# A change to a kernel

A Trainium2 kernel in Tile for eight cores. Each change is traced through the code before it is run; then its result is given, and at the end why.

## The inputs

From the reference program:

~~~python
D_MODEL = 2048
BATCH = 1
SEQ = 512
DEPTH = 2
N_MIXERS = 2
N_SSD_LAYERS = (DEPTH + 1) // 2
N_SB_LAYERS = DEPTH // 2
PLE_DIM = 256
SSD_EXPAND = 2
SSD_D_INNER = SSD_EXPAND * D_MODEL
SSD_HEAD_DIM = 64
SSD_N_HEADS = SSD_D_INNER // SSD_HEAD_DIM
SSD_N_GROUPS = 8
SSD_HEADS_PER_GROUP = SSD_N_HEADS // SSD_N_GROUPS
SSD_D_STATE = 128
SSD_D_CONV = 4
SSD_CHUNK = 128
SSD_CONV_DIM = SSD_D_INNER + 2 * SSD_N_GROUPS * SSD_D_STATE
SSD_IN_DIM = SSD_D_INNER + SSD_CONV_DIM + SSD_N_HEADS
SB_HEAD_DIM = 128
SB_N_HEADS = D_MODEL // SB_HEAD_DIM
SB_WIDTH = SB_N_HEADS * SB_HEAD_DIM
SB_QBLOCK = 128
NORM_EPS = 1e-6
GATED_NORM_EPS = 1e-5
kernel_name = "ssd_stickbreaking_interleaved_ple"
_drawn_inputs = setup_float32
def setup_float32(seed: int = 0) -> dict:
    key = jax.random.key(0)
    ks = jax.random.split(key, 24)
    f32 = jnp.float32
    nrm = lambda k, shape, sc: jax.random.normal(k, shape, f32) * sc
    dt0 = jnp.exp(jax.random.uniform(ks[7], (N_SSD_LAYERS, SSD_N_HEADS), f32)
                  * (math.log(0.1) - math.log(0.001)) + math.log(0.001))
    return {
        "x": nrm(ks[0], (BATCH, SEQ, D_MODEL), 1.0),
        "p": nrm(ks[1], (DEPTH, BATCH, SEQ, PLE_DIM), 1.0),
        "norm_w": 1.0 + nrm(ks[2], (DEPTH, D_MODEL), 0.02),
        "ssd_in_w": nrm(ks[3], (N_SSD_LAYERS, D_MODEL, SSD_IN_DIM), D_MODEL ** -0.5),
        "ssd_conv_w": nrm(ks[4], (N_SSD_LAYERS, SSD_D_CONV, SSD_CONV_DIM), SSD_D_CONV ** -0.5),
        "ssd_conv_b": nrm(ks[5], (N_SSD_LAYERS, SSD_CONV_DIM), 0.02),
        "ssd_dt_bias": dt0 + jnp.log(-jnp.expm1(-dt0)),
        "ssd_a_log": jnp.log(jax.random.uniform(ks[8], (N_SSD_LAYERS, SSD_N_HEADS), f32, 1.0, 16.0)),
        "ssd_d": 1.0 + nrm(ks[9], (N_SSD_LAYERS, SSD_N_HEADS), 0.02),
        "ssd_gnorm_w": 1.0 + nrm(ks[10], (N_SSD_LAYERS, SSD_D_INNER), 0.02),
        "ssd_out_w": nrm(ks[11], (N_SSD_LAYERS, SSD_D_INNER, D_MODEL), SSD_D_INNER ** -0.5),
        "sb_in_w": nrm(ks[12], (N_SB_LAYERS, D_MODEL, 4 * SB_WIDTH), D_MODEL ** -0.5),
        "sb_qn_w": 1.0 + nrm(ks[13], (N_SB_LAYERS, SB_HEAD_DIM), 0.02),
        "sb_kn_w": 1.0 + nrm(ks[14], (N_SB_LAYERS, SB_HEAD_DIM), 0.02),
        "sb_out_w": nrm(ks[15], (N_SB_LAYERS, SB_WIDTH, D_MODEL), SB_WIDTH ** -0.5),
        "ple_norm_w": 1.0 + nrm(ks[16], (DEPTH, D_MODEL), 0.02),
        "ple_gate_w": nrm(ks[17], (DEPTH, D_MODEL, D_MODEL), D_MODEL ** -0.5),
        "ple_proj_w": nrm(ks[18], (DEPTH, PLE_DIM, D_MODEL), 0.5 * PLE_DIM ** -0.5),
    }
def setup_float32(seed=0):
    import zlib
    import numpy as np
    out = dict(_drawn_inputs(seed))
    spreads = {}
    factors = {'ssd_conv_b': 2.789,
     'ssd_d': 5.352,
     'ssd_gnorm_w': 4.082,
     'sb_qn_w': 8.0,
     'sb_kn_w': 8.0,
     'ple_norm_w': 8.0}
    for name, (base, spread) in spreads.items():
        noise = np.random.default_rng([zlib.crc32(name.encode()), seed]).standard_normal(out[name].shape)
        drawn = base * np.exp(spread * noise) if base else spread * noise
        out[name] = __import__('jax').numpy.asarray(drawn.astype(out[name].dtype))
    for name, factor in factors.items():
        out[name] = (out[name] * factor).astype(out[name].dtype)
    return out
def setup_inputs():
    return {k: jnp.asarray(v).astype(jnp.bfloat16) for k, v in setup_float32(0).items()}
~~~

## The kernel

This version passes the check below.

~~~python
from concourse import bass, mybir
from concourse.masks import make_identity
BF = mybir.dt.bfloat16
F32 = mybir.dt.float32
ACT = mybir.ActivationFunctionType
ALU = mybir.AluOpType
GROUPS = [list(range(8))]
NCH = 4
L = 128
D = 2048
KT = 16
EPS = 1e-6
GEPS = 1e-5
ORDER = ""
SPIN = 40
class Queue:
    def __init__(self, steps, engine, name, depend, marks, group=1):
        self.steps, self.engine, self.name, self.group = steps, engine, name, group
        self.depend, self.marks = depend, marks
    def __getattr__(self, fn):
        def call(*args, mark=None, after=None, **kw):
            def go():
                done = getattr(self.engine, fn)(*args, **kw)
                if mark:
                    self.marks[mark] = done
                if after:
                    self.depend(done, self.marks[after])
            self.add(go)
        return call
    def add(self, f):
        last = self.steps[-1] if self.steps else None
        if last is None or last[0] != self.name or len(last[1]) >= self.group:
            last = (self.name, [])
            self.steps.append(last)
        last[1].append(f)
def input_shard_spec():
    ax = ("core_a", "core_b", "hbm")
    return {
        "x": (None, None, ax),
        "norm_w": (None, ax),
        "p": ("core_a", None, ("core_b", "hbm"), None),
        "ssd_dt_bias": (None, ax),
        "ssd_a_log": (None, ax),
        "ssd_d": (None, ax),
        "ssd_gnorm_w": (None, ax),
        "ssd_out_w": (None, None, ax),
        "sb_out_w": (None, None, ax),
        "ple_norm_w": (None, ax),
        "ple_gate_w": (None, None, ax),
        "ple_proj_w": (None, None, ax),
    }
def bc_in(ap, n):
    p, m = ap.shape
    return ap.unsqueeze(2).to_broadcast([p, m, n])
def bc_mid(ap, n):
    p, m = ap.shape
    return ap.unsqueeze(1).to_broadcast([p, n, m])
def kernel(tc, ins, outs):
    nc = tc.nc
    ins = {k: v[tuple(slice(None) for _ in v.shape)] for k, v in ins.items()}
    V, S, P, T, SP = nc.vector, nc.scalar, nc.gpsimd, nc.tensor, nc.sync
    pid_sp = nc.sync.partition_id()
    pid_ac = nc.scalar.partition_id()
    x = ins["x"][0]
    in_w = ins["ssd_in_w"][0]
    sb_w = ins["sb_in_w"][0]
    out = outs[0][0]
    P0_cm = tc.tile_pool(name="keep", bufs=1)
    P0 = P0_cm.__enter__()
    work_cm = tc.tile_pool(name="work", bufs=2)
    work = work_cm.__enter__()
    ps_mm_cm = tc.tile_pool(name="psmm", bufs=4, space=bass.MemoryType.PSUM)
    ps_mm = ps_mm_cm.__enter__()
    ps_tp_cm = tc.tile_pool(name="pstp", bufs=2, space=bass.MemoryType.PSUM)
    ps_tp = ps_tp_cm.__enter__()
    ps_sm_cm = tc.tile_pool(name="pssm", bufs=2, space=bass.MemoryType.PSUM)
    ps_sm = ps_sm_cm.__enter__()
    def mm(shape):
        return ps_mm.tile(shape, F32, name="mm", tag="mm")
    def tpp(shape):
        return ps_tp.tile(shape, BF, name="tp", tag="tp")
    def smp(shape):
        return ps_sm.tile(shape, F32, name="sm", tag="sm")
    def f520(nm):
        return work.tile([128, 520], F32, name=nm, tag="f520", bufs=8)
    def b512(nm):
        return work.tile([128, 512], BF, name=nm, tag="b512", bufs=8)
    def f256(nm):
        return work.tile([128, 256], F32, name=nm, tag="f256", bufs=5)
    def b256(nm):
        return work.tile([128, 256], BF, name=nm, tag="b256", bufs=5)
    def heads(ap):
        return ap.rearrange("p (h d) -> p h d", h=8)
    ygat = [P0.tile([128, 8, 4, L], BF, name=f"ygat{c}") for c in range(NCH)]
    agp = [P0.tile([128, 2, 8, 129], F32, name=f"agp{i}") for i in range(2)]
    agat = [agp[c // 2][:, c % 2] for c in range(NCH)]
    bgat = [P0.tile([128, 8, 129], F32, name=f"bgat{c}")[:] for c in range(NCH)]
    ogat = [ygat[c][:, :, 0:2, :] for c in range(NCH)]
    W_out = P0.tile([128, 32, 256], BF, name="W_out")
    W_pr = P0.tile([128, 4, 256], BF, name="W_pr")
    W_g0 = P0.tile([128, KT, 256], BF, name="W_g0")
    W_x = P0.tile([128, KT, 512], BF, name="W_x")
    W_bc = P0.tile([128, 2, KT, 128], BF, name="W_bc")
    W_z = P0.tile([128, KT, 512], BF, name="W_z")
    W_dt = P0.tile([128, 2, 64], BF, name="W_dt")
    W_vg = W_x
    W_qk = [P0.tile([128, 8, 512], BF, name="W_qk0")[:], W_bc[:].rearrange("p a k c -> p (a k c)").rearrange("p (k c) -> p k c", c=512)]
    wz = W_z[:].rearrange("p k c -> p (k c)").rearrange("p (a k c) -> p a k c", a=2, c=256)
    W_so, W_g1 = wz[:, 0], wz[:, 1]
    h = P0.tile([128, NCH, 256], F32, name="h")
    pgat = h[:].bitcast(BF).rearrange("p c (l f) -> p (c l) f", l=2)
    p_sb = P0.tile([128, 256], BF, name="p_sb")
    dgat = P0.tile([128, 8, 36], F32, name="dgat")
    dsum = P0.tile([128, 36], F32, name="dsum")
    sq4 = P0.tile([128, 4], F32, name="sq4")
    rx4 = P0.tile([128, 4], F32, name="rx4")
    xs = P0.tile([128, NCH, 256], BF, name="xs")
    pph = P0.tile([128, 2 * NCH, 256], BF, name="pph")
    ident = P0.tile([128, 128], BF, name="ident")
    one_bf = P0.tile([1, 128], BF, name="one_bf")
    qk_w = P0.tile([128, 1], F32, name="qk_w")
    U_bf = P0.tile([128, 128], BF, name="U_bf")
    SL_bf = P0.tile([128, 128], BF, name="SL_bf")
    mats = P0.tile([128, 3, 128], F32, name="mats")
    nhalf = P0.tile([128, 8], F32, name="nhalf")
    pad = P0.tile([128, 1], F32, name="pad")
    halfc = P0.tile([128, 1], F32, name="halfc")
    cols = P0.tile([128, 64], F32, name="cols")
    rows24 = P0.tile([128, 24], F32, name="rows24")
    diagD = P0.tile([128, 4, 128], BF, name="diagD")
    rb = P0.tile([128, 512], F32, name="rb")
    xpre = P0.tile([128, 6, 259], BF, name="xpre")
    dec = [heads(f520("dec")[:].bitcast(BF)[:, 0:1024]) for c in range(NCH)]
    stf = P0.tile([128, 512], F32, name="stf")
    stage = P0.tile([40, 128], BF, name="stage")
    nstage = P0.tile([4, 128], BF, name="nstage")
    srow = P0.tile([1, 24], BF, name="srow")
    dt = P0.tile([128, NCH * 8], F32, name="dt")
    adt = P0.tile([128, NCH * 8], F32, name="adt")
    ex = P0.tile([128, 3, NCH * 8], F32, name="ex")
    dv = P0.tile([128, 4, NCH * 8], F32, name="dv")
    ea = P0.tile([128, 8], F32, name="ea")
    kT = P0.tile([128, 2, 512], BF, name="kT")
    vv = P0.tile([128, NCH, 256], BF, name="vv")
    order_cm = tc.manual_schedule()
    order_cm.__enter__()
    sbv = sb_w.rearrange("(k p) (j c) -> p k j c", p=128, j=4)
    cw, cb = ins["ssd_conv_w"][0], ins["ssd_conv_b"]
    NW0, NW1, PN, GN, CW, CB, QN = 0, 2, 4, 8, 12, 36, 42
    def row(c0, n):
        return stage[c0 - 4:c0 - 4 + n, :]
    def depend(late, early):
        tc.add_manual_dep(late.ins, early.ins.name, mybir.DependencyInfo(mybir.DependencyClass.Sync, mybir.DependencyReason.DATA), reason="transfers in order of need")
    def load_x(q, k0, k1):
        return SP.dma_start(
            out=W_x[:, k0:k1, q * 256:(q + 1) * 256],
            in_=in_w[k0 * 128:k1 * 128, bass.ds(pid_sp * 512 + 4096 + q * 256, 256)].rearrange("(k p) c -> p k c", p=128),
        )
    SP.dma_start(out=xs[:], in_=x.rearrange("(c p) f -> p c f", p=128))
    S.dma_start(out=nstage[:], in_=ins["norm_w"].rearrange("l (k p) -> (l k) p", p=128))
    P.dma_start(out=srow[:, 0:8], in_=ins["ssd_dt_bias"])
    P.dma_start(out=srow[:, 8:16], in_=ins["ssd_a_log"])
    P.dma_start(out=srow[:, 16:24], in_=ins["ssd_d"])
    SP.dma_start(out=W_dt[:], in_=in_w[bass.ds(pid_sp * 256, 256), 10240:10304].rearrange("(j p) c -> p j c", p=128))
    load_x(0, 0, 8)
    SP.dma_start(out=row(PN, 4), in_=ins["ple_norm_w"].rearrange("l (k p) -> (l k) p", p=128))
    SP.dma_start(out=row(GN, 4), in_=ins["ssd_gnorm_w"][0].rearrange("(k p) -> k p", p=128))
    for t in range(4):
        S.dma_start(out=row(CW + 4 * t, 4), in_=cw[t, bass.ds(pid_ac * 512, 512)].rearrange("(k p) -> k p", p=128))
    S.dma_start(out=row(CW + 16, 4), in_=cw[:, bass.ds(pid_ac * 128 + 4096, 128)])
    S.dma_start(out=row(CW + 20, 4), in_=cw[:, bass.ds(pid_ac * 128 + 5120, 128)])
    SP.dma_start(out=row(QN, 1), in_=ins["sb_qn_w"])
    SP.dma_start(out=row(QN + 1, 1), in_=ins["sb_kn_w"])
    SP.dma_start(out=row(CB, 4), in_=cb[0, bass.ds(pid_sp * 512, 512)].rearrange("(k p) -> k p", p=128))
    SP.dma_start(out=row(CB + 4, 1), in_=cb[:, bass.ds(pid_sp * 128 + 4096, 128)])
    SP.dma_start(out=row(CB + 5, 1), in_=cb[:, bass.ds(pid_sp * 128 + 5120, 128)])
    load_x(0, 8, 16)
    def load_rest(after):
        depend(load_x(1, 0, 8), after)
        load_x(1, 8, 16)
        for i in range(2):
            SP.dma_start(out=W_bc[:, i], in_=in_w[:, bass.ds(pid_sp * 128 + 8192 + 1024 * i, 128)].rearrange("(k p) c -> p k c", p=128))
        for q in range(2):
            SP.dma_start(
                out=W_z[:, q * 8:(q + 1) * 8, :],
                in_=in_w[q * 1024:(q + 1) * 1024, bass.ds(pid_sp * 512, 512)].rearrange("(k p) c -> p k c", p=128),
            )
        for q in range(4):
            SP.dma_start(
                out=W_out[:, q * 8:(q + 1) * 8, :],
                in_=ins["ssd_out_w"][0, q * 1024:(q + 1) * 1024, :].rearrange("(k p) c -> p k c", p=128),
            )
        SP.dma_start(out=W_pr[:], in_=ins["ple_proj_w"].rearrange("l (k p) c -> p (l k) c", p=128))
        SP.dma_start(out=p_sb[:], in_=ins["p"][0, 0])
        for q in range(2):
            SP.dma_start(out=W_g0[:, q * 8:(q + 1) * 8, :], in_=ins["ple_gate_w"][0, q * 1024:(q + 1) * 1024, :].rearrange("(k p) c -> p k c", p=128))
        for j in range(2):
            SP.dma_start(out=W_qk[0][:, :, j * 256:(j + 1) * 256], in_=sbv[:, 0:8, j, bass.ds(pid_sp * 256, 256)])
    def load_vg():
        for j in range(2):
            SP.dma_start(out=W_vg[:, :, j * 256:(j + 1) * 256], in_=sbv[:, :, 2 + j, bass.ds(pid_sp * 256, 256)])
    def load_k():
        for j in range(2):
            SP.dma_start(out=W_qk[1][:, :, j * 256:(j + 1) * 256], in_=sbv[:, 8:16, j, bass.ds(pid_sp * 256, 256)])
    def load_tail():
        for q in range(2):
            SP.dma_start(out=W_so[:, q * 8:(q + 1) * 8, :], in_=ins["sb_out_w"][0, q * 1024:(q + 1) * 1024, :].rearrange("(k p) c -> p k c", p=128), after=f"mix{2 * q + 1}")
        for q in range(2):
            SP.dma_start(out=W_g1[:, q * 8:(q + 1) * 8, :], in_=ins["ple_gate_w"][1, q * 1024:(q + 1) * 1024, :].rearrange("(k p) c -> p k c", p=128), after=f"ple{2 * q + 1}")
    make_identity(nc, ident[:])
    V.memset(nhalf[:], -0.5)
    V.memset(halfc[:], 0.5)
    V.memset(mats[:], 1.0)
    V.memset(one_bf[:], 1.0)
    V.memset(U_bf[:], 0.0)
    P.affine_select(out=mats[:, 0, :], in_=mats[:, 0, :], pattern=[[1, 128]], compare_op=ALU.is_ge, fill=0.0, base=0, channel_multiplier=-1)
    P.affine_select(out=mats[:, 1, :], in_=mats[:, 1, :], pattern=[[-1, 128]], compare_op=ALU.is_gt, fill=0.0, base=0, channel_multiplier=1)
    tps = tpp([128, 4])
    T.transpose(tps[:], nstage[:], ident[0:4, 0:4])
    V.tensor_copy(cols[:, 0:4], tps[:])
    def tapcol(t, j):
        i = CW + (4 * t + j if j < 4 else 16 + 4 * (j - 4) + t)
        return cols[:, i:i + 1]
    cc_cm = tc.collective(
        replica_groups=GROUPS,
        shared_outs=[t[:] for t in (*ygat, *agp, dgat)] + bgat + [pgat],
        sems=7 * NCH + 2,
    )
    cc = cc_cm.__enter__()
    sems = iter(cc.sems)
    def bcast(dst, src, pat, form="repeat"):
        sem = next(sems)
        def go():
            inc = cc.remote_dma_broadcast_einops(dst, src, remote_sem=sem, **{form: pat})
            cc.wait_inc(sem, inc, acquire=[dst])
        if isinstance(P, Queue):
            P.add(go)
        else:
            go()
    def rstd_of(dst, src, n, scale, eps):
        m = work.tile([128, 8], F32, name="rst", tag="rst", bufs=4)
        V.tensor_scalar(m[:, 0:n], src, scale, eps, op0=ALU.mult, op1=ALU.add)
        P.tensor_tensor(out=dst, in0=m[:, 0:n], in1=nhalf[:, 0:n], op=ALU.pow)
    def send_sq(sq):
        pay = work.tile([128, 129], F32, name="pay", tag="pay", bufs=4)
        junk = b256("junk")
        S.activation(junk[:], sq, ACT.Square, accum_out=pay[:, 128:129])
        return pay
    def send_rows(pay, src, wcol, gat, n=129):
        pt = tpp([128, 2, 128])
        for j in range(2):
            T.transpose(pt[:, j, :], src[:, j * 128:(j + 1) * 128], ident[:])
        V.tensor_tensor(pay[:, 0:128].bitcast(BF).rearrange("p (j t) -> p j t", j=2), pt[:], bc_in(cols[:, wcol:wcol + 2], 128), op=ALU.mult)
        bcast(gat[:, :, 0:n], pay[:, 0:n], "R p f -> S p R f")
    def recv_rstd(c, gat, scale, eps, nm):
        ssum = work.tile([128, 1], F32, name="ssum", tag="ssum")
        V.tensor_reduce(ssum[:], gat[c][:, :, 128:129].rearrange("p r o -> p (r o)"), axis=mybir.AxisListType.X, op=ALU.add)
        r = work.tile([128, 1], F32, name=nm, tag=nm, bufs=4)
        rstd_of(r[:], ssum[:], 1, scale, eps)
        return r
    def hview(gat, c, kk):
        return gat[c][:, kk // 2, (kk % 2) * 64:(kk % 2) * 64 + 64].bitcast(BF)
    dps = smp([128, NCH, 64])
    dpay = f520("dpay")[:, 0:288].rearrange("p (d f) -> p d f", d=8)
    for c in range(NCH):
        pay = work.tile([128, 129], F32, name="pay", tag="pay", bufs=4)
        send_rows(pay, xs[:, c, :], NW0, agat[c], 128)
        for j in range(2):
            T.matmul(dps[:, c, :], lhsT=pay[:, j * 64:(j + 1) * 64].bitcast(BF), rhs=W_dt[:, j, :], start=(j == 0), stop=(j == 1))
    for c in range(NCH):
        junk = b256("junk")
        S.activation(junk[:], xs[:, c, :], ACT.Square, accum_out=sq4[:, c:c + 1])
    V.tensor_copy(dpay[:, :, 0:32].rearrange("p d (c h) -> p d c h", c=NCH), dps[:].rearrange("p c (d h) -> p d c h", d=8))
    V.tensor_copy(dpay[:, :, 32:36], bc_mid(sq4[:], 8))
    bcast(dgat[:], dpay, "R p S f -> S p R f", "rearrange")
    load_rest(P.memset(pad[:], 0.0))
    spp = mm([128, 512])
    for i in range(SPIN):
        T.matmul(spp[:, 0:128], lhsT=U_bf[:], rhs=U_bf[:], start=True, stop=True)
    steps = []
    V, S, P, SP = (Queue(steps, e, n, depend, {}) for e, n in ((V, "V"), (S, "S"), (P, "P"), (SP, "D")))
    T = Queue(steps, T, "T", depend, {}, 4)
    SP.marks = V.marks
    def setup_cols():
        V.tensor_copy(U_bf[:], mats[:, 0, :])
        V.tensor_copy(SL_bf[:], mats[:, 1, :])
        V.memset(xpre[:, :, 0:3], 0.0)
        tps = tpp([128, 40])
        T.transpose(tps[:], stage[:], ident[0:40, 0:40])
        V.tensor_copy(cols[:, 4:44], tps[:])
        V.tensor_scalar(qk_w[:], cols[:, QN:QN + 1], cols[:, QN + 1:QN + 2], 128.0 ** -0.5, op0=ALU.mult, op1=ALU.mult)
        rps = smp([128, 24])
        T.matmul(rps[:], lhsT=one_bf[:], rhs=srow[:], start=True, stop=True)
        V.tensor_copy(rows24[:], rps[:])
        for j in range(4):
            P.tensor_tensor(out=diagD[:, j, :].rearrange("p (a d) -> p a d", a=2), in0=ident[:].rearrange("p (a d) -> p a d", a=2), in1=bc_in(rows24[:, 16 + 2 * j:18 + 2 * j], 64), op=ALU.mult)
    rx = [rx4[:, c:c + 1] for c in range(NCH)]
    def norm_rows():
        V.tensor_reduce(dsum[:], dgat[:].rearrange("p r f -> p f r"), axis=mybir.AxisListType.X, op=ALU.add)
        rstd_of(rx4[:], dsum[:, 32:36], 4, 1.0 / D, EPS)
        dg = f520("dg")[:, 0:512].rearrange("p (c t) -> p c t", c=NCH)
        V.tensor_tensor(dg, bc_mid(ident[:], NCH), bc_in(rx4[:], 128), op=ALU.mult)
        ps = smp([128, 512])
        T.matmul(ps[:], lhsT=mats[:, 2, :], rhs=dg, start=True, stop=True)
        S.activation(rb[:], ps[:], ACT.Copy)
    def decays():
        dv0 = dv[:, 0, :].rearrange("p (c h) -> p c h", c=NCH)
        V.tensor_tensor(dv0, dsum[:, 0:32].rearrange("p (c h) -> p c h", c=NCH), bc_in(rx4[:], 8), op=ALU.mult)
        V.tensor_tensor(dv0, dv0, bc_mid(rows24[:, 0:8], NCH), op=ALU.add)
        S.activation(dv[:, 1, :], dv[:, 0, :], ACT.Abs)
        S.activation(dv[:, 2, :], dv[:, 1, :], ACT.Exp, scale=-1.0)
        S.activation(dv[:, 3, :], dv[:, 2, :], ACT.Ln, bias=1.0)
        S.activation(ea[:], rows24[:, 8:16], ACT.Exp)
        V.scalar_tensor_tensor(dt[:], dv[:, 0, :], 0.0, dv[:, 3, :], op0=ALU.max, op1=ALU.add)
        V.scalar_tensor_tensor(adt[:].rearrange("p (c h) -> p c h", c=NCH), dt[:].rearrange("p (c h) -> p c h", c=NCH), -1.0, bc_mid(ea[:], NCH), op0=ALU.mult, op1=ALU.mult)
    def decay_cols():
        exs = smp([128, 3, NCH * 8])
        for i in range(3):
            T.matmul(exs[:, i, :], lhsT=mats[:, i, :], rhs=adt[:], start=True, stop=True)
        S.activation(ex[:], exs[:], ACT.Exp)
    def decay_mat(c):
        rh = f520("rh")[:].bitcast(BF)[:, 0:1024]
        rh3 = heads(rh)
        P.tensor_tensor(out=rh3, in0=bc_mid(U_bf[:], 8), in1=bc_in(adt[:, c * 8:(c + 1) * 8], 128), op=ALU.mult)
        for q in range(2):
            sg = smp([128, 4, 128])
            T.matmul(sg[:], lhsT=SL_bf[:], rhs=rh3[:, q * 4:(q + 1) * 4, :], start=True, stop=True)
            S.activation(dec[c][:, q * 4:(q + 1) * 4, :], sg[:], ACT.Exp)
    xbc = {}
    zs = {}
    accs = {}
    def xproj(hf, j):
        t0 = hf * 256
        if hf not in xbc:
            xbc[hf] = work.tile([128, 6, 256], BF, name="xbc", tag="xbc", bufs=2)
        ps = mm([128, 256])
        for k in range(KT):
            w = W_x[:, k, j * 128:(j + 1) * 128] if j < 4 else W_bc[:, j - 4, k, :]
            T.matmul(ps[:], lhsT=w, rhs=agp[hf][:, :, k // 2, (k % 2) * 64:(k % 2) * 64 + 64].bitcast(BF), start=(k == 0), stop=(k == KT - 1))
        accs[hf, j] = ps
    def conv(hf, j):
        t0 = hf * 256
        ps = accs[hf, j]
        if hf == 1:
            V.tensor_copy(xpre[:, j, 0:3], xpre[:, j, 256:259])
        V.tensor_tensor(xpre[:, j, 3:259], ps[:], rb[:, t0:t0 + 256], op=ALU.mult)
        acc = f256("acc")
        S.activation(acc[:], xpre[:, j, 3:259], ACT.Identity, scale=tapcol(3, j), bias=cols[:, CB + j:CB + j + 1])
        for t in range(3):
            V.scalar_tensor_tensor(acc[:], xpre[:, j, t:t + 256], tapcol(t, j), acc[:], op0=ALU.mult, op1=ALU.add)
        accs[hf, j] = acc
    def silu(hf, j):
        S.activation(xbc[hf][:, j, :], accs[hf, j][:], ACT.Silu)
    def zproj(c):
        ps = mm([128, 512])
        for k in range(KT):
            T.matmul(ps[:], lhsT=hview(agat, c, k), rhs=W_z[:, k, :], start=(k == 0), stop=(k == KT - 1))
        z = b512("z")
        S.activation(z[:], ps[:], ACT.Silu, scale=rx[c])
        zs[c] = z
    def send_p():
        pp_ = tpp([128, 2, 128])
        for j in range(2):
            T.transpose(pp_[:, j, :], p_sb[:, j * 128:(j + 1) * 128], ident[:])
        pT = b256("pT")
        S.activation(pT[:].rearrange("p (j t) -> p j t", j=2), pp_[:], ACT.Copy)
        bcast(pgat, pT[:], "R p f -> S p R f")
    def embed(lc):
        ps = smp([128, 256])
        for j in range(2):
            T.matmul(ps[:], lhsT=pgat[:, lc, j * 128:(j + 1) * 128], rhs=W_pr[:, (lc // NCH) * 2 + j, :], start=(j == 0), stop=(j == 1))
        S.activation(pph[:, lc, :], ps[:], ACT.Copy, scale=0.5)
    stb = {}
    def scan_chunk(c):
        hf, o = c // 2, (c % 2) * 128
        xb = xbc[hf]
        dt_c = dt[:, c * 8:(c + 1) * 8]
        sp = smp([128, 128])
        T.matmul(sp[:], lhsT=xb[:, 4, o:o + 128], rhs=xb[:, 5, o:o + 128], start=True, stop=True)
        pt = tpp([128, 5, 128])
        for j in range(5):
            T.transpose(pt[:, j, :], xb[:, j, o:o + 128], ident[:])
        scm = b256("scm")
        V.tensor_tensor(scm[:, 0:128], sp[:], U_bf[:], op=ALU.mult)
        M = dec[c]
        V.tensor_tensor(M, dec[c], bc_mid(scm[:, 0:128], 8), op=ALU.mult)
        xdt = b512("xdt")
        V.tensor_tensor(heads(xdt[:]), pt[:, 0:4, :].rearrange("p j (a d) -> p (j a) d", a=2), bc_in(dt_c, 64), op=ALU.mult)
        if c < NCH - 1:
            Bt = b256("Bt")
            S.activation(Bt[:, 0:128], pt[:, 4, :], ACT.Copy)
            xde = b512("xde")
            P.tensor_tensor(out=heads(xde[:]), in0=heads(xdt[:]), in1=bc_in(ex[:, 1, c * 8:(c + 1) * 8], 64), op=ALU.mult)
        yd = mm([128, 512])
        for j in range(4):
            T.matmul(yd[:, j * 128:(j + 1) * 128], lhsT=xb[:, j, o:o + 128], rhs=diagD[:, j, :], start=(j == 0), stop=False, skip_group_check=True)
        for hh in range(8):
            T.matmul(yd[:, hh * 64:(hh + 1) * 64], lhsT=M[:, hh, :], rhs=xdt[:, hh * 64:(hh + 1) * 64], start=False, stop=(hh == 7), skip_group_check=True)
        y = b512("y")
        if c > 0:
            yo = mm([128, 512])
            T.matmul(yo[:], lhsT=xb[:, 5, o:o + 128], rhs=stb[c][:], start=True, stop=True)
            t1 = f520("t1")[:, 0:512]
            V.tensor_tensor(heads(t1), heads(yo[:]), bc_in(ex[:, 0, c * 8:(c + 1) * 8], 64), op=ALU.mult)
            V.tensor_tensor(t1, t1, yd[:], op=ALU.add)
            V.tensor_tensor(y[:], t1, zs[c][:], op=ALU.mult)
        else:
            V.tensor_tensor(y[:], yd[:], zs[c][:], op=ALU.mult)
        yn = b512("yn")
        gss = work.tile([128, 1], F32, name="gss", tag="gss")
        S.activation(yn[:], y[:], ACT.Square, accum_out=gss[:])
        if c < NCH - 1:
            if c > 0:
                P.tensor_tensor(out=heads(stf[:]), in0=heads(stf[:]), in1=bc_in(ex[:, 2, c * 8:(c + 1) * 8], 64), op=ALU.mult)
            cs = mm([128, 512])
            T.matmul(cs[:], lhsT=Bt[:, 0:128], rhs=xde[:], start=True, stop=True)
            nb = b512("stb")
            if c == 0:
                S.activation(nb[:], cs[:], ACT.Copy)
                V.tensor_copy(stf[:], cs[:])
            else:
                V.tensor_tensor(stf[:], stf[:], cs[:], op=ALU.add)
                S.activation(nb[:], stf[:], ACT.Copy)
            stb[c + 1] = nb
        rg = work.tile([128, 1], F32, name="rg", tag="rg")
        rstd_of(rg[:], gss[:], 1, 1.0 / 512, GEPS)
        V.tensor_scalar(yn[:], y[:], rg[:], None, op0=ALU.mult)
        pt2 = tpp([128, 4, 128])
        for j in range(4):
            T.transpose(pt2[:, j, :], yn[:, j * 128:(j + 1) * 128], ident[:])
        yp = b512("yp")[:].rearrange("p (j t) -> p j t", j=4)
        V.tensor_tensor(yp, pt2[:], bc_in(cols[:, GN:GN + 4], 128), op=ALU.mult)
        bcast(ygat[c][:], yp, "R p b t -> S p R b t")
    def send_h(c, wcol, gat):
        hb = b256("hb")
        V.tensor_copy(hb[:], h[:, c, :])
        pay = send_sq(h[:, c, :])
        send_rows(pay, hb[:], wcol, gat[c])
    def out_proj0(c):
        ps = mm([128, 256])
        for kk in range(32):
            T.matmul(ps[:], lhsT=ygat[c][:, kk // 4, kk % 4, :], rhs=W_out[:, kk, :], start=(kk == 0), stop=(kk == 31))
        V.tensor_tensor(h[:, c, :], ps[:], xs[:, c, :], op=ALU.add, mark=f"mix{c}")
        send_h(c, PN, agat)
    def gate(c, W_g):
        rh = recv_rstd(c, agat, 4.0 / D, 4.0 * EPS, "rgate")
        ps = mm([128, 256])
        for kk in range(KT):
            T.matmul(ps[:], lhsT=hview(agat, c, kk), rhs=W_g[:, kk, :], start=(kk == 0), stop=(kk == KT - 1))
        th = f256("th")
        S.activation(th[:], ps[:], ACT.Tanh, scale=rh[:])
        return th
    def gate0(c):
        th = gate(c, W_g0)
        V.scalar_tensor_tensor(th[:], th[:], 1.0, pph[:, c, :], op0=ALU.add, op1=ALU.mult)
        V.tensor_tensor(h[:, c, :], h[:, c, :], th[:], op=ALU.add, mark=f"ple{c}")
        send_h(c, NW1, bgat)
    qTs, gsl = {}, {}
    def in_proj1(c):
        r = recv_rstd(c, bgat, 1.0 / D, EPS, "rsb")
        qk = mm([128, 512])
        for kk in range(KT):
            T.matmul(qk[:], lhsT=hview(bgat, c, kk), rhs=W_qk[kk // 8][:, kk % 8, :], start=(kk == 0), stop=(kk == KT - 1))
        ss4 = work.tile([128, 4], F32, name="ss4", tag="ss4")
        junk = b512("junk5")
        for i in range(4):
            S.activation(junk[:, i * 128:(i + 1) * 128], qk[:, i * 128:(i + 1) * 128], ACT.Square, scale=r[:], accum_out=ss4[:, i:i + 1])
        vg = mm([128, 512])
        for kk in range(KT):
            T.matmul(vg[:], lhsT=hview(bgat, c, kk), rhs=W_vg[:, kk, :], start=(kk == 0), stop=(kk == KT - 1))
        r4 = work.tile([128, 4], F32, name="r4", tag="r4")
        rstd_of(r4[:], ss4[:], 4, 1.0 / 128, EPS)
        V.tensor_scalar(r4[:], r4[:], r[:], None, op0=ALU.mult)
        qkn = b512("qkn")
        V.tensor_tensor(qkn[:].rearrange("p (i d) -> p i d", i=4), qk[:].rearrange("p (i d) -> p i d", i=4), bc_in(r4[:], 128), op=ALU.mult)
        S.activation(vv[:, c, :], vg[:, 0:256], ACT.Copy, scale=r[:])
        gs = f256("gs")
        S.activation(gs[:], vg[:, 256:512], ACT.Silu, scale=r[:])
        gsl[c] = gs
        pt = tpp([128, 4, 128])
        for i in range(4):
            T.transpose(pt[:, i, :], qkn[:, i * 128:(i + 1) * 128], ident[:])
        qT = b256("qT")
        V.tensor_scalar(qT[:].rearrange("p (i t) -> p i t", i=2), pt[:, 0:2, :], qk_w[:], None, op0=ALU.mult)
        V.tensor_copy(kT[:, :, c * L:(c + 1) * L], pt[:, 2:4, :])
        qTs[c] = qT
    def attend(c):
        Wd = (c + 1) * L
        ths, atts, aTs = [], [], []
        for hd in range(2):
            sc = mm([128, 512])
            T.matmul(sc[:, 0:Wd], lhsT=qTs[c][:, hd * 128:(hd + 1) * 128], rhs=kT[:, hd, 0:Wd], start=True, stop=True)
            th = f520("ath")
            S.activation(th[:, 0:Wd], sc[:, 0:Wd], ACT.Tanh, scale=0.5)
            P.affine_select(out=th[:, Wd - 128:Wd], in_=th[:, Wd - 128:Wd], pattern=[[-1, 128]], compare_op=ALU.is_gt, fill=-1.0, base=0, channel_multiplier=1)
            ths.append(th)
        for hd in range(2):
            th = ths[hd]
            om = f520("om")
            V.tensor_scalar(om[:, 0:Wd], th[:, 0:Wd], -1.0, 1.0, op0=ALU.mult, op1=ALU.add)
            V.tensor_tensor_scan(om[:, 0:Wd][:, ::-1], om[:, 0:Wd][:, ::-1], halfc[:].to_broadcast([128, Wd]), 1.0, op0=ALU.mult, op1=ALU.mult)
            att = b512("att")
            V.scalar_tensor_tensor(att[:, 0:Wd - 1], th[:, 0:Wd - 1], 1.0, om[:, 1:Wd], op0=ALU.add, op1=ALU.mult)
            V.tensor_scalar(att[:, Wd - 1:Wd], th[:, Wd - 1:Wd], 1.0, None, op0=ALU.add)
            atts.append(att)
        for hd in range(2):
            pt = tpp([128, 4, 128])
            for b in range(c + 1):
                T.transpose(pt[:, b, :], atts[hd][:, b * 128:(b + 1) * 128], ident[:])
            aT = b512("aT")[:].rearrange("p (b t) -> p b t", b=4)
            S.activation(aT[:, 0:c + 1, :], pt[:, 0:c + 1, :], ACT.Copy, scale=0.5)
            aTs.append(aT)
        po = smp([128, 256])
        for hd in range(2):
            for b in range(c + 1):
                T.matmul(po[:, hd * 128:(hd + 1) * 128], lhsT=aTs[hd][:, b, :], rhs=vv[:, b, hd * 128:(hd + 1) * 128], start=(b == 0), stop=(b == c))
        og = b256("og")
        V.tensor_tensor(og[:], po[:], gsl[c][:], op=ALU.mult)
        pt = tpp([128, 2, 128])
        for j in range(2):
            T.transpose(pt[:, j, :], og[:, j * 128:(j + 1) * 128], ident[:])
        op_ = b256("opay")[:].rearrange("p (j t) -> p j t", j=2)
        V.tensor_copy(op_, pt[:])
        bcast(ogat[c], op_, "R p b t -> S p R b t")
    def out_proj1(c):
        ps = mm([128, 256])
        for kk in range(KT):
            T.matmul(ps[:], lhsT=ogat[c][:, kk // 2, kk % 2, :], rhs=W_so[:, kk, :], start=(kk == 0), stop=(kk == KT - 1))
        V.tensor_tensor(h[:, c, :], h[:, c, :], ps[:], op=ALU.add)
        send_h(c, PN + 2, agat)
    def gate1(c):
        th = gate(c, W_g1)
        V.scalar_tensor_tensor(th[:], th[:], 1.0, pph[:, NCH + c, :], op0=ALU.add, op1=ALU.mult)
        fp = work.tile([128, 129], F32, name="fp", tag="pay", bufs=4)[:, 0:128]
        V.tensor_tensor(fp.bitcast(BF), h[:, c, :], th[:], op=ALU.add)
        dst = bgat[c][:, :, 0:128]
        bcast(dst, fp, "R p f -> S p R f")
        SP.dma_start(out=out[c * L:(c + 1) * L, :].rearrange("p (r f) -> p r f", r=8), in_=dst.bitcast(BF))
    norm_rows()
    setup_cols()
    decays()
    decay_cols()
    for c in range(NCH):
        decay_mat(c)
    for hf in range(2):
        for j in range(6):
            xproj(hf, j)
            conv(hf, j)
            silu(hf, j)
        if hf:
            load_vg()
            load_k()
        for c in (2 * hf, 2 * hf + 1):
            zproj(c)
        for c in (2 * hf, 2 * hf + 1):
            scan_chunk(c)
    send_p()
    for lc in range(2 * NCH):
        embed(lc)
    for stage in (out_proj0, gate0, in_proj1, attend):
        for c in range(NCH):
            stage(c)
    load_tail()
    for stage in (out_proj1, gate1):
        for c in range(NCH):
            stage(c)
    for i in [int(n) for n in ORDER.split()] or range(len(steps)):
        for f in steps[i][1]:
            f()
    order_cm.__exit__(None, None, None)
    cc_cm.__exit__(None, None, None)
    for cm in (ps_sm_cm, ps_tp_cm, ps_mm_cm, work_cm, P0_cm):
        cm.__exit__(None, None, None)
~~~

## The check

Each version is built for the chip and then run in the instruction-level simulator with its race detector on. The run must end, and the outputs must be finite and agree with the reference within bounds. A version can fail by a data race, a semaphore race, a deadlock, NaN or inf, wrong values, a read of memory that it has not written, or a refusal by the build. The simulator fills memory that was never written with NaN and refuses most reads of bytes that still belong to an earlier tile. Tile gives a tile its slot at its first write; tiles of one tag take their slots in the order in which the code first writes them, while other ready work may be reordered; a deadlock over slots is found when the kernel is built.

## Change 1, to the kernel above

~~~diff
--- before.py
+++ after.py
@@ -12,7 +12,7 @@
 EPS = 1e-6
 GEPS = 1e-5
 ORDER = ""
-SPIN = 40
+SPIN = (18, 24)
 class Queue:
     def __init__(self, steps, engine, name, depend, marks, group=1):
         self.steps, self.engine, self.name, self.group = steps, engine, name, group
@@ -158,23 +158,22 @@
         )
     SP.dma_start(out=xs[:], in_=x.rearrange("(c p) f -> p c f", p=128))
     S.dma_start(out=nstage[:], in_=ins["norm_w"].rearrange("l (k p) -> (l k) p", p=128))
-    P.dma_start(out=srow[:, 0:8], in_=ins["ssd_dt_bias"])
-    P.dma_start(out=srow[:, 8:16], in_=ins["ssd_a_log"])
-    P.dma_start(out=srow[:, 16:24], in_=ins["ssd_d"])
     SP.dma_start(out=W_dt[:], in_=in_w[bass.ds(pid_sp * 256, 256), 10240:10304].rearrange("(j p) c -> p j c", p=128))
     load_x(0, 0, 8)
-    SP.dma_start(out=row(PN, 4), in_=ins["ple_norm_w"].rearrange("l (k p) -> (l k) p", p=128))
-    SP.dma_start(out=row(GN, 4), in_=ins["ssd_gnorm_w"][0].rearrange("(k p) -> k p", p=128))
     for t in range(4):
-        S.dma_start(out=row(CW + 4 * t, 4), in_=cw[t, bass.ds(pid_ac * 512, 512)].rearrange("(k p) -> k p", p=128))
-    S.dma_start(out=row(CW + 16, 4), in_=cw[:, bass.ds(pid_ac * 128 + 4096, 128)])
-    S.dma_start(out=row(CW + 20, 4), in_=cw[:, bass.ds(pid_ac * 128 + 5120, 128)])
-    SP.dma_start(out=row(QN, 1), in_=ins["sb_qn_w"])
-    SP.dma_start(out=row(QN + 1, 1), in_=ins["sb_kn_w"])
-    SP.dma_start(out=row(CB, 4), in_=cb[0, bass.ds(pid_sp * 512, 512)].rearrange("(k p) -> k p", p=128))
-    SP.dma_start(out=row(CB + 4, 1), in_=cb[:, bass.ds(pid_sp * 128 + 4096, 128)])
-    SP.dma_start(out=row(CB + 5, 1), in_=cb[:, bass.ds(pid_sp * 128 + 5120, 128)])
-    load_x(0, 8, 16)
+        e, pid = ((S, pid_ac), (SP, pid_sp))[t % 2]
+        e.dma_start(out=row(CW + 4 * t, 4), in_=cw[t, bass.ds(pid * 512, 512)].rearrange("(k p) -> k p", p=128))
+    def load_small():
+        SP.dma_start(out=row(CB, 4), in_=cb[0, bass.ds(pid_sp * 512, 512)].rearrange("(k p) -> k p", p=128))
+        SP.dma_start(out=row(CB + 4, 1), in_=cb[:, bass.ds(pid_sp * 128 + 4096, 128)])
+        SP.dma_start(out=row(CB + 5, 1), in_=cb[:, bass.ds(pid_sp * 128 + 5120, 128)])
+        SP.dma_start(out=srow[:, 0:8], in_=ins["ssd_dt_bias"])
+        SP.dma_start(out=srow[:, 8:16], in_=ins["ssd_a_log"])
+        SP.dma_start(out=srow[:, 16:24], in_=ins["ssd_d"])
+        SP.dma_start(out=row(PN, 4), in_=ins["ple_norm_w"].rearrange("l (k p) -> (l k) p", p=128))
+        SP.dma_start(out=row(GN, 4), in_=ins["ssd_gnorm_w"][0].rearrange("(k p) -> k p", p=128))
+        SP.dma_start(out=row(QN, 1), in_=ins["sb_qn_w"])
+        SP.dma_start(out=row(QN + 1, 1), in_=ins["sb_kn_w"])
     def load_rest(after):
         depend(load_x(1, 0, 8), after)
         load_x(1, 8, 16)
@@ -207,20 +206,23 @@
             SP.dma_start(out=W_so[:, q * 8:(q + 1) * 8, :], in_=ins["sb_out_w"][0, q * 1024:(q + 1) * 1024, :].rearrange("(k p) c -> p k c", p=128), after=f"mix{2 * q + 1}")
         for q in range(2):
             SP.dma_start(out=W_g1[:, q * 8:(q + 1) * 8, :], in_=ins["ple_gate_w"][1, q * 1024:(q + 1) * 1024, :].rearrange("(k p) c -> p k c", p=128), after=f"ple{2 * q + 1}")
+    def tapcol(t, j):
+        i = CW + (4 * t + j if j < 4 else 16 + 4 * (j - 4) + t)
+        return cols[:, i:i + 1]
+    V.memset(U_bf[:], 0.0)
     make_identity(nc, ident[:])
+    V.memset(mats[:], 1.0)
     V.memset(nhalf[:], -0.5)
     V.memset(halfc[:], 0.5)
-    V.memset(mats[:], 1.0)
     V.memset(one_bf[:], 1.0)
-    V.memset(U_bf[:], 0.0)
-    P.affine_select(out=mats[:, 0, :], in_=mats[:, 0, :], pattern=[[1, 128]], compare_op=ALU.is_ge, fill=0.0, base=0, channel_multiplier=-1)
-    P.affine_select(out=mats[:, 1, :], in_=mats[:, 1, :], pattern=[[-1, 128]], compare_op=ALU.is_gt, fill=0.0, base=0, channel_multiplier=1)
+    spp = mm([128, 512])
+    def spin(n):
+        for i in range(n):
+            T.matmul(spp[:, 0:128], lhsT=U_bf[:], rhs=U_bf[:], start=True, stop=True)
+    spin(SPIN[0])
     tps = tpp([128, 4])
     T.transpose(tps[:], nstage[:], ident[0:4, 0:4])
     V.tensor_copy(cols[:, 0:4], tps[:])
-    def tapcol(t, j):
-        i = CW + (4 * t + j if j < 4 else 16 + 4 * (j - 4) + t)
-        return cols[:, i:i + 1]
     cc_cm = tc.collective(
         replica_groups=GROUPS,
         shared_outs=[t[:] for t in (*ygat, *agp, dgat)] + bgat + [pgat],
@@ -262,21 +264,35 @@
         return gat[c][:, kk // 2, (kk % 2) * 64:(kk % 2) * 64 + 64].bitcast(BF)
     dps = smp([128, NCH, 64])
     dpay = f520("dpay")[:, 0:288].rearrange("p (d f) -> p d f", d=8)
-    for c in range(NCH):
-        pay = work.tile([128, 129], F32, name="pay", tag="pay", bufs=4)
-        send_rows(pay, xs[:, c, :], NW0, agat[c], 128)
-        for j in range(2):
-            T.matmul(dps[:, c, :], lhsT=pay[:, j * 64:(j + 1) * 64].bitcast(BF), rhs=W_dt[:, j, :], start=(j == 0), stop=(j == 1))
+    pays = [work.tile([128, 129], F32, name="pay", tag="pay", bufs=4) for c in range(NCH)]
     for c in range(NCH):
         junk = b256("junk")
         S.activation(junk[:], xs[:, c, :], ACT.Square, accum_out=sq4[:, c:c + 1])
+    S.dma_start(out=row(CW + 16, 4), in_=cw[:, bass.ds(pid_ac * 128 + 4096, 128)])
+    S.dma_start(out=row(CW + 20, 4), in_=cw[:, bass.ds(pid_ac * 128 + 5120, 128)])
+    for i in range(2):
+        pt = tpp([128, 4, 128])
+        for j in range(4):
+            T.transpose(pt[:, j, :], xs[:, 2 * i + j // 2, (j % 2) * 128:(j % 2) * 128 + 128], ident[:])
+        for c in (2 * i, 2 * i + 1):
+            made = V.tensor_tensor(pays[c][:, 0:128].bitcast(BF).rearrange("p (j t) -> p j t", j=2), pt[:, 2 * (c % 2):2 * (c % 2) + 2, :], bc_in(cols[:, NW0:NW0 + 2], 128), op=ALU.mult)
+            if i == 0:
+                bcast(agat[c][:, :, 0:128], pays[c][:, 0:128], "R p f -> S p R f")
+        if i == 0:
+            depend(load_x(0, 8, 16), made)
+            load_small()
+    for c in range(NCH):
+        for j in range(2):
+            T.matmul(dps[:, c, :], lhsT=pays[c][:, j * 64:(j + 1) * 64].bitcast(BF), rhs=W_dt[:, j, :], start=(j == 0), stop=(j == 1))
+    V.tensor_copy(dpay[:, :, 32:36], bc_mid(sq4[:], 8))
     V.tensor_copy(dpay[:, :, 0:32].rearrange("p d (c h) -> p d c h", c=NCH), dps[:].rearrange("p c (d h) -> p d c h", d=8))
-    V.tensor_copy(dpay[:, :, 32:36], bc_mid(sq4[:], 8))
     bcast(dgat[:], dpay, "R p S f -> S p R f", "rearrange")
+    for c in (2, 3):
+        bcast(agat[c][:, :, 0:128], pays[c][:, 0:128], "R p f -> S p R f")
     load_rest(P.memset(pad[:], 0.0))
-    spp = mm([128, 512])
-    for i in range(SPIN):
-        T.matmul(spp[:, 0:128], lhsT=U_bf[:], rhs=U_bf[:], start=True, stop=True)
+    P.affine_select(out=mats[:, 0, :], in_=mats[:, 0, :], pattern=[[1, 128]], compare_op=ALU.is_ge, fill=0.0, base=0, channel_multiplier=-1)
+    P.affine_select(out=mats[:, 1, :], in_=mats[:, 1, :], pattern=[[-1, 128]], compare_op=ALU.is_gt, fill=0.0, base=0, channel_multiplier=1)
+    spin(SPIN[1])
     steps = []
     V, S, P, SP = (Queue(steps, e, n, depend, {}) for e, n in ((V, "V"), (S, "S"), (P, "P"), (SP, "D")))
     T = Queue(steps, T, "T", depend, {}, 4)
~~~

### Trace

1. Hunks in order.
 - `SPIN = (18, 24)`: the count becomes a pair.
 - Early transfers: three `srow` loads leave the Pool queue for SP. Conv-tap rows alternate between S and SP. Bias, norm and `QN` rows go into `load_small`. `load_x(0, 8, 16)` leaves the top.
 - Constants: `tapcol` moves, `V.memset(U_bf[:], 0.0)` comes first, and both `affine_select` calls on `mats` leave. `spp` (tag `mm`) and `spin` are created, and 18 matmuls run ahead of the `nstage` transpose.
 - First sends: `pays` (tag `pay`, bufs 4), the Squares first, two conv rows on S, two paired PSUM tiles (tag `tp`), a dependence on `made`, and the dt matmuls in a separate loop.
 - Tail: the two `dpay` copies swap, the broadcast order becomes agat0, agat1, dgat, agat2, agat3, the `affine_select` pair lands after the `pad` memset, then `spin(SPIN[1])`.

2. SPIN. Is the old scalar use `range(SPIN)` left anywhere? The diff removes it, and only `spin(SPIN[0])` and `spin(SPIN[1])` remain. `range(18)` and `range(24)` are valid. Inside `spin`, `T` is looked up at call time. Both calls precede `T = Queue(...)`, so they reach the raw engine.

3. Rows of `stage`. `row(c0, n)` is `stage[c0-4 : c0-4+n]`, and the transpose in `setup_cols` reads all 40 rows, so one lost row would be NaN.
 - PN 4..7 gives rows 0..3, and GN gives rows 4..7, both in `load_small`.
 - Taps: t=0 gives rows 8..11 (S), t=1 12..15 (SP), t=2 16..19 (S), t=3 20..23 (SP).
 - CW+16 gives 24..27 and CW+20 gives 28..31, both on S after the Squares.
 - CB gives 32..35, CB+4 gives 36, CB+5 gives 37, and QN gives 38 and 39.
 All 40 are covered once, on disjoint partitions. Is the partition register used by its own engine? `e, pid = ((S, pid_ac), (SP, pid_sp))[t % 2]` pairs each engine with its own id, and the late S rows use `pid_ac`.
 Does `for stage in (out_proj0, ...)` rebind `stage` before a `row` call? `load_small()` runs far earlier, and `setup_cols` evaluates `stage[:]` before that loop.

4. `srow`. Columns 0:8, 8:16 and 16:24 are all written by `load_small`, which is called once, in the `i == 0` trip. The tensors are bf16, like `srow`, so no cast is requested. That matters because the Trainium skill's DMA page ties casts to the Pool queue. The reader `rhs=srow[:]` is in `setup_cols`, later, and Tile orders it behind the loads.

5. The SP queue gate. `depend(load_x(0, 8, 16), made)`: SP stops at this load until `made` finishes. Can `made` need something behind it on SP? `made` is the i=0, c=1 multiply on V. It needs `pt` and `cols[:, 0:2]`, part of the copy into `cols[:, 0:4]`. `pt` needs `xs` (the first SP transfer) and `ident`; `cols[:, 0:4]` needs `nstage` (S) and `ident`. None sits behind the gate. `W_dt`, `load_x(0, 0, 8)` and the t=1, 3 taps are issued ahead of it. No cycle.
 Is `made` an instruction object? V is raw at this point, and the same call's result supplies `done` for `depend` through the `mix` marks. It is traced before the load, so the edge points backward in program order.

6. `spp` and the early spin. First matmul: lhsT and rhs are `U_bf`, written by the preceding `V.memset(U_bf[:], 0.0)`, so no unwritten bytes are read. Each is M=128, N=128 fp32, 512 bytes of one bank. It takes the first `mm` slot of four, and the next `mm` tile is in `xproj(0, 0)`.
 The tile lives until the 42nd matmul; `xproj` follows on the same T order, with three other slots free. Nobody reads `spp`. The later `V.tensor_copy(U_bf[:], mats[:, 0, :])` rewrites an operand of the spin. It is in `setup_cols`, traced after both spins, so Tile holds a write-after-read there.

7. `mats`. `V.memset(mats[:], 1.0)` is still first. The two `affine_select` calls are traced before the queues replace the engines, so `P` is raw GpSimd and the operands are SBUF. First readers: `mats[:, 2, :]` in `norm_rows` (never touched by the selects), then `mats[:, 0, :]` and `mats[:, 1, :]` in `setup_cols`, and all three in `decay_cols`. Each comes after its writer in the trace, so none meets the unmasked ones.

8. The paired transposes. i=0: j=0,1 read `xs[:, 0, 0:128]` and `[128:256]`; j=2,3 read `xs[:, 1, ...]`. i=1 reads chunks 2 and 3 the same way. Consumers: c=0 takes `pt[:, 0:2]`, c=1 takes `2:4`, c=2 takes `0:2`, c=3 takes `2:4`. The indices agree.
 Size is 4×128×2 = 1024 bytes, within one 2 KiB bank. The Trainium skill says a 2-byte PE transpose never accumulates, and each block is an even, unit-step run starting on a word, so elements land where addressed. V reads after all four writes. Input and weight shapes `[128, 2, 128]` match. The tile order for tag `tp` is `tps`, i=0, i=1: the third reuses the slot of `tps`, freed by the copy into `cols`, which V runs before any multiply.

9. `pays`. Four tiles exist together with bufs=4. First writes run 0, 1, 2, 3. Can a fifth be demanded while these are held? The next `pay` is in `send_h` of `out_proj0`, after the dt matmuls and all four broadcasts. Column 128 is unwritten, but every reader takes `0:128` or halves of it. `junk` (tag b256, bufs 5) takes four slots, freed as soon as each Square ends.

10. dt product. For each c, the j=0 matmul starts and j=1 adds, with no other group opened between, so clearing the bank's bits for c+1 leaves the finished data of c intact. This closes the question that the PSUM page raises about two open groups. The `dpay` copies write columns 0:32 and 32:36, disjoint; `sq4` is filled by four Squares traced earlier. All 36 columns are written before the broadcast.

11. Broadcast order and semaphores. `next(sems)` now serves agat0, agat1, dgat, agat2, agat3. Every core runs the same program, so the k-th semaphore means the same transfer everywhere. Total: 4 + 1 here, then ygat 4, pgat 1, three `send_h` rounds 12, ogat 4, final 4 = 30 = `7 * NCH + 2`. None is reused.
 Could a wait on Pool stall for a peer that waits behind it? If `wait_inc` blocks in place, each core has issued transfer k before waiting on k, and the sources of transfer k depend only on local work. dgat's source needs T, V, S and `W_dt`, not Pool work behind a wait. No cross-core cycle follows. `xproj(1, j)` reads `agp[1]` only after its acquires.

12. The other gate: `load_rest(P.memset(pad[:], 0.0))` sits after the agat3 broadcast. It holds `load_x(1, 0, 8)` behind Pool work that needs nothing from W_x. `load_small` is ahead of it on SP. Both W_x halves of q=0 and q=1 are still loaded in full: k 0..8 and 8..16 for each.

13. Weighing. Every moved row still has one writer before its reader, slot counts hold, and the semaphore total matches. The riskiest new access is the gated `load_x(0, 8, 16)` with `load_small` behind it on SP; it closes because `made` needs only `xs`, `nstage` and `ident`. The forecast is a pass. The remaining doubt is the collective helper, whose code is not printed.

Verdict before the run: it passes the check (chance of passing: 90 in 100).

### Result

The version passed the check.

## Why change 1 passed

A near version read memory that it had not written, or went out of bounds:

~~~text
concourse.bass_interp.WorkerFailure: Worker process crashed during simulation: 1 (exit code 1), 2 (exit code 1), 3 (exit code 1), 4 (exit code 1), 5 (exit code 1), 6 (exit code 1), 7 (exit code 1), 8 (exit code 1)
Worker 1 raised ValueError: stage_158: access pattern [[512, 4], [1, 512]] at element offset 1024, with 2-byte elements, spans bytes [0, 1024) of each partition, counted from the tensor's first byte there, but the tensor's bytes there are [0, 256). On trn2 a run past the end does not wrap into the next partition: it lands on whatever is allocated after the tensor in the same one. Keep the access inside the tensor, or allocate one tensor that covers the whole range
[cut]
~~~

From that version to this one:

~~~diff
--- before.py
+++ after.py
@@ -161,11 +161,11 @@
     SP.dma_start(out=W_dt[:], in_=in_w[bass.ds(pid_sp * 256, 256), 10240:10304].rearrange("(j p) c -> p j c", p=128))
     load_x(0, 0, 8)
-    S.dma_start(out=row(CW, 16).rearrange("(t k) p -> t k p", k=4), in_=cw[:, bass.ds(pid_ac * 512, 512)].rearrange("t (k p) -> t k p", p=128))
-    S.dma_start(out=row(CW + 16, 4), in_=cw[:, bass.ds(pid_ac * 128 + 4096, 128)])
-    S.dma_start(out=row(CW + 20, 4), in_=cw[:, bass.ds(pid_ac * 128 + 5120, 128)])
-    SP.dma_start(out=row(CB, 4), in_=cb[0, bass.ds(pid_sp * 512, 512)].rearrange("(k p) -> k p", p=128))
-    SP.dma_start(out=row(CB + 4, 1), in_=cb[:, bass.ds(pid_sp * 128 + 4096, 128)])
-    SP.dma_start(out=row(CB + 5, 1), in_=cb[:, bass.ds(pid_sp * 128 + 5120, 128)])
+    for t in range(4):
+        e, pid = ((S, pid_ac), (SP, pid_sp))[t % 2]
+        e.dma_start(out=row(CW + 4 * t, 4), in_=cw[t, bass.ds(pid * 512, 512)].rearrange("(k p) -> k p", p=128))
     def load_small():
+        SP.dma_start(out=row(CB, 4), in_=cb[0, bass.ds(pid_sp * 512, 512)].rearrange("(k p) -> k p", p=128))
+        SP.dma_start(out=row(CB + 4, 1), in_=cb[:, bass.ds(pid_sp * 128 + 4096, 128)])
+        SP.dma_start(out=row(CB + 5, 1), in_=cb[:, bass.ds(pid_sp * 128 + 5120, 128)])
         SP.dma_start(out=srow[:, 0:8], in_=ins["ssd_dt_bias"])
         SP.dma_start(out=srow[:, 8:16], in_=ins["ssd_a_log"])
@@ -269,4 +269,6 @@
         junk = b256("junk")
         S.activation(junk[:], xs[:, c, :], ACT.Square, accum_out=sq4[:, c:c + 1])
+    S.dma_start(out=row(CW + 16, 4), in_=cw[:, bass.ds(pid_ac * 128 + 4096, 128)])
+    S.dma_start(out=row(CW + 20, 4), in_=cw[:, bass.ds(pid_ac * 128 + 5120, 128)])
     for i in range(2):
         pt = tpp([128, 4, 128])
~~~

The conv-tap rows are where the near version broke. The passing version loads them in four transfers, `out=row(CW + 4 * t, 4)`. With `CW` = 12, `row` gives `stage` rows 8 to 11, 12 to 15, 16 to 19 and 20 to 23. Each destination walks four partitions in dim 0 and 128 bf16 elements, 256 bytes, inside each.

The near version wrote all sixteen rows at once through `row(CW, 16).rearrange("(t k) p -> t k p", k=4)`. That puts `t` in dim 0 and leaves `k` stepping whole partitions in a later dim. The message shows the folded result: `[[512, 4], [1, 512]]` at element offset 1024, which is row 8 of 128 elements. Its 512-element run covers 1024 bytes of a partition where the tensor has 256, so the simulator refused it.

The DMA page of the Trainium skill states the deciding rule: the partition comes from dim 0 only, and later steps stay in that partition's row. The blocking may be done on the DRAM side. The page says such a destination builds on trn2 and mis-addresses; the near version on a chip is not run.

The trace in hindsight. The forecast was right. Step 3 decided the tap rows: it recounted all 40 rows of `stage` once each. It never tested whether a later dim of a destination crosses partitions, the fault in the near version, and step 13 ranked the gated `load_x(0, 8, 16)` as riskiest instead.

Step 11's "the sources of transfer k depend only on local work" holds for the five sends moved here but not for every send: the source of a `ygat` send is computed from rows gathered into `agp` and `dgat`. Step 11 rested on a guess, "If `wait_inc` blocks in place": by default that call only declares a count and holds no engine, so the call itself could not stall Pool; this core's later reads and writes of the buffer in `acquire=[dst]` wait for the count. Its "not Pool work behind a wait" for dgat's source holds whatever engine `make_identity` uses, which is not printed: the call is traced before the collective opens, ahead of every send and `wait_inc`. Its total of 30 against `7 * NCH + 2` recounts correctly. The pass settles, for the checker, the helper doubt left in step 13.

To carry over. When several row transfers into an SBUF tile are merged or split, write out the destination's dims and check that only dim 0 steps partitions and that each run fits the tile's row; do the blocking on the DRAM side or in separate transfers.
